# A change to a kernel

A Trainium2 kernel in raw Bass. Each change is traced through the code before it is run; then its result is given, and at the end why.

## The inputs

From the reference program:

~~~python
D_MODEL = 1024
BATCH = 1
SEQ = 256
DEPTH = 2
GRID_W = 64
CTX_LEN = 256
EPS = 1e-6
N_BRANCH = 4
BRANCH_W = 512
POOL_GROUPS = 4
POOL_GC = BRANCH_W // POOL_GROUPS
POOL_WINDOWS = (2, 4, 8, 16)
DIFF_HEADS = 4
DIFF_DH = 64
DIFF_DV = BRANCH_W // DIFF_HEADS
DIFF_QBLOCK = 128
ROPE_BASE = 10000.0
SGU_GROUPS = 4
SGU_GC = BRANCH_W // SGU_GROUPS
SGU_CHUNK = 128
NA_HEADS = 8
NA_DH = BRANCH_W // NA_HEADS
NA_WIN_R = 8
NA_WIN_C = 16
N_EXPERTS = 16
EC_CAPACITY = 2
D_EXPERT = 1024
COL_SIZES = (
    DIFF_HEADS * 2 * DIFF_DH,
    BRANCH_W,
    BRANCH_W,
    BRANCH_W,
    DIFF_HEADS * 2 * DIFF_DH,
    BRANCH_W,
    BRANCH_W,
    BRANCH_W,
    BRANCH_W,
    N_BRANCH * D_MODEL,
)
KV_COLS = sum(COL_SIZES[:4])
IN_COLS = sum(COL_SIZES)
kernel_name = "hybrid_gated_branch_dit_block"
_drawn_inputs = setup_inputs
def setup_inputs(seed: int = 0) -> dict:
    key = jax.random.key(seed)
    ks = jax.random.split(key, 24)
    nrm = lambda k, shape, s: jax.random.normal(k, shape, jnp.float32) * s
    D, L, E, F = D_MODEL, DEPTH, N_EXPERTS, D_EXPERT
    return {
        'x': nrm(ks[0], (BATCH, SEQ, D), 1.0),
        'c': nrm(ks[1], (BATCH, D), 1.0),
        'ctx': nrm(ks[2], (BATCH, CTX_LEN, D), 1.0),
        'c_ctx': nrm(ks[3], (D,), 1.0),
        'w_mod': nrm(ks[4], (L, D, 6 * D), 0.5 * D ** -0.5),
        'b_mod': nrm(ks[5], (L, 6 * D), 0.02),
        'norm1_g': 1.0 + nrm(ks[6], (L, D), 0.02),
        'norm2_g': 1.0 + nrm(ks[7], (L, D), 0.02),
        'w_in': nrm(ks[8], (L, D, IN_COLS), D ** -0.5),
        'pool_w': nrm(ks[9], (L, POOL_GROUPS, POOL_GC, POOL_GC), POOL_GC ** -0.5),
        'pool_scale': 1.0 + nrm(ks[10], (L, BRANCH_W), 0.1),
        'diff_lambda': nrm(ks[11], (L, 4, DIFF_DH), 0.1),
        'diff_subln_g': 1.0 + nrm(ks[12], (L, DIFF_DV), 0.02),
        'sgu_norm_g': 1.0 + nrm(ks[13], (L, BRANCH_W), 0.02),
        'sgu_w': nrm(ks[14], (L, SGU_GROUPS, SGU_CHUNK, SGU_CHUNK), SGU_CHUNK ** -0.5),
        'sgu_b': 1.0 + nrm(ks[15], (L, SGU_GROUPS, SGU_CHUNK), 0.1),
        'na_rpb': nrm(ks[16], (L, NA_HEADS, 2 * NA_WIN_R - 1, 2 * NA_WIN_C - 1), 0.1),
        'w_br': nrm(ks[17], (L, N_BRANCH, BRANCH_W, D), BRANCH_W ** -0.5),
        'w_out': nrm(ks[18], (L, D, D), D ** -0.5),
        'router_w': nrm(ks[19], (L, D, E), D ** -0.5),
        'moe_w1': nrm(ks[20], (L, E, D, F), D ** -0.5),
        'moe_w3': nrm(ks[21], (L, E, D, F), D ** -0.5),
        'moe_w2': nrm(ks[22], (L, E, F, D), F ** -0.5),
        'final_g': 1.0 + nrm(ks[23], (D,), 0.02),
    }
def setup_inputs(seed=0):
    import zlib
    import numpy as np
    out = dict(_drawn_inputs(seed))
    spreads = {}
    factors = {'norm1_g': 5.33,
     'norm2_g': 5.848,
     'diff_lambda': 3.451,
     'diff_subln_g': 8.0,
     'sgu_norm_g': 8.0,
     'sgu_b': 3.22,
     'na_rpb': 8.0,
     'final_g': 2.908}
    for name, (base, spread) in spreads.items():
        noise = np.random.default_rng([zlib.crc32(name.encode()), seed]).standard_normal(out[name].shape)
        drawn = base * np.exp(spread * noise) if base else spread * noise
        out[name] = __import__('jax').numpy.asarray(drawn.astype(out[name].dtype))
    for name, factor in factors.items():
        out[name] = (out[name] * factor).astype(out[name].dtype)
    return out
~~~

## The kernel

This version passes the check below. Parts that the changes do not touch are left out, as marked.

~~~python
import math
from contextlib import ExitStack
import numpy as np
import concourse.bass as bass
from concourse import mybir
D = 1024
T = 256
L = 2
GRID_W = 64
NBR = 4
E = 16
CAP = 2 * T // E
# ... lines 13 to 16 left out
KD = D // 128
MQ = 256
PQ = D // MQ
NEG = -1.0e30
NSLOT = 6
ESLOT = 12
EXTRA = NSLOT // 2
GROUPS = [("su", "f", 3584), ("sv", "t", 4096), ("pz", "f", 3072), ("dk", "f", 0), ("dv", "t", 512),
# ... lines 25 to 75 left out
class Signal:
    def __init__(self, sem, per_layer):
        self.sem, self.per_layer = sem, per_layer
    def at(self, layer, count):
        return self.sem, sum(self.per_layer[:layer]) + count
# ... lines 81 to 89 left out
def w_units(l):
    units, later, nw, na, nt = [], [], 0, 0, 0
    for i, (name, kind, col) in enumerate(GROUPS):
        wide = name in KV or streams(l) == 2
        tiles = 4 if wide else 2
        for ch in range(4):
# ... lines 96 to 100 left out
            else:
                units.append(dict(kind="part", name=name, ch=ch, q=q, banks=[(nw + m) % 4 for m in range(tiles)]))
                if ch == 3:
                    for m in range(tiles):
                        nt += m < tiles - 1
                        units.append(dict(kind="tile", name=name, m=m, q=q, bank=(nw + m) % 4, last=m == tiles - 1,
# ... lines 107 to 120 left out
def splits_here(u):
    return u["kind"] == "w" or (u["kind"] == "part" and u["ch"] < 3) or (u["kind"] == "tile" and u["last"])
# ... lines 123 to 141 left out
def mod_steps(l):
    first = [(l, q) for q in range(3 * PQ, 5 * PQ)] + ([(l + 1, q) for q in range(2 * PQ)] if l + 1 < L else [])
    second = [(l, q) for q in range(2 * PQ, 3 * PQ)] + [(l, q) for q in range(5 * PQ, 6 * PQ)]
    return first, second
def merge_steps(l):
    first, second = mod_steps(l)
    half, slots = NBR * KD // 2, attention_slots(l)
    steps = []
    for n in range(2 * half):
# ... lines 151 to 153 left out
        todo, start, at_ = (first, 0, n) if n < half else (second, len(first), n - half)
# ... lines 155 to 168 left out
def build(nc, A, out):
# ... lines 170 to 175 left out
    with ctx:
# ... lines 177 to 180 left out
        def counter(name):
            return ctx.enter_context(nc.semaphore(name))
        ring = sb("ring", [128, NSLOT, 1024])
        x = sb("x", [128, 4, D])
# ... lines 185 to 232 left out
        mT = [x_flat[:, :].rearrange("p (k t) -> p k t", k=KD), x_flat[:, 2 * D:].rearrange("p (k t) -> p k t", k=KD)]
        g1b = unit_of(6).rearrange("p (a b) -> p a b", a=2)
        htmp = unit_of(6).rearrange("p (a b) -> p a b", a=4)
        g2r = unit_of(7)[:, 0:D]
        xn = work[:, 0:8, :].rearrange("p (m a) b -> p m (a b)", m=4)
        xT = work[:, 0:8, :].rearrange("p (m a) b -> p m (a b)", m=4)
        sq_junk = nab_all[:, 2048:3072]
        espace = [arena[:, 0, :], arena[:, 1, :], arena[:, 2, :], arena[:, 3, :], nab_all[:, 0:2048],
                  arena[:, 4, :], arena[:, 5, :], e_wr[:, 0, :], e_wr[:, 1, :], e_h[:, 0, :], e_h[:, 1, :], e_h[:, 2, :]]
        xspace = [ring[:, 2 * e:2 * e + 2, :].rearrange("p a b -> p (a b)") for e in range(EXTRA)]
        xsT = unit_of(6)[:, 0:1024].rearrange("p (a b) -> p a b", a=KD)
        hid = unit_of(6)[:, 1024:2048]
        sil = unit_of(7)[:, 1024:2048]
        toks = sil
        hidT = e_h[:, 3, 0:1024].rearrange("p (a b) -> p a b", a=KD)
        ysb = e_h[:, 3, 1024:2048]
        combT = nab_all[:, 2048:2560].rearrange("p (a b) -> p a b", a=4)
        selg = nab_all[:, 2560:3072].rearrange("p (a b) -> p a b", a=4)
        afT = unit_of(6)[0:32, 0:256]
        afR = unit_of(6)[0:32, 256:768].rearrange("p (a b) -> p a b", a=2)
        top = unit_of(6)[0:32, 768:800]
        fin_out = unit_of(0, 1)
        fin_gain = unit_of(1)[:, 0:D]
        ident = cst[:, C_ID:C_ID + 128]
        cosT, sinT = cst[:, C_COS:C_COS + T], cst[:, C_SIN:C_SIN + T]
        iota1 = cst[:, C_IOTA:C_IOTA + CAP]
        ss, ms, rstd = small[:, 0:4], small[:, 4:8], small[:, 8:12]
        half = small[:, 12:16]
        nmx = small[:, 16:20].rearrange("p (a b) -> p a b", a=2)
        rs = small[:, 20:24].rearrange("p (a b) -> p a b", a=2)
        rr = small[:, 24:32].rearrange("p (a b) -> p a b", a=4)
        lam = small[:, 32:40]
        subg = small[:, 40:41]
        oss, oms, orstd = small[:, 44:48], small[:, 48:52], small[:, 52:56]
        vst = small[:, 56:80].rearrange("p (a b) -> p a b", a=4)
        vmv = small[:, 80:88].rearrange("p (a b) -> p a b", a=4)
        vms, vrstd = small[:, 88:92], small[:, 92:96]
        rmx, rsum, rinv = small[:, 128:132], small[:, 132:136], small[:, 136:140]
        p_t = work[:, 0:4, :].rearrange("p (a b) c -> p a b c", a=2)
        at = work[:, 4:6, :]
        on = work[:, 6, :]
        sgt = work[:, 7:9, :]
        mix_tmp = lambda c: unit_of(7)[:, 1024 + 512 * (c % 2):1536 + 512 * (c % 2)]
        NT = [2 * streams(l) for l in range(L)]
        norms = [(0, 0, 2), (0, 1, streams(0)), (1, 0, 2), (1, 1, streams(1)), (2, 0, 1)]
        loaded = [counter(f"slot_loaded{i}") for i in range(NSLOT)]
        e_loaded = [counter(f"expert_loaded{i}") for i in range(ESLOT)]
# ... lines 280 to 285 stand in the diff
        bias_loaded = counter("bias_loaded")
        bias_masked = signal("bias_masked", 1, 1)
        half_ready = counter("half_ready")
        cond_ready = counter("cond_ready")
        MOD0 = 2 * PQ
        MODS = [len(mod_steps(l)[0]) + len(mod_steps(l)[1]) for l in range(L)]
        MS = [MOD0 + MODS[0], MODS[1]]
        mod_half = signal("mod_half", *MS)
        mod_sum = signal("mod_sum", *MS)
        mod_part = signal("mod_part", *MS)
        mod_cols = signal("mod_cols", 3, 1)
        mod_ready = signal("mod_ready", 3, 1)
        MODULATED = [(0, 1), (0, 3), (0, 2), (1, 1)]
        NGB = [PQ * streams(l) + PQ for l in range(L)]
        gate_bc = signal("gate_bc", *NGB)
        gate_rows = signal("gate_rows", *NGB)
        NN = [2 * n for _, _, n in norms]
        sq_done = signal("sq_done", *NN)
        rstd_done = signal("rstd_done", *[n for _, _, n in norms[:4]], 2)
        xn_ready = signal("xn_ready", *NN)
        xt_ready = signal("xt_ready", 8, 8)
        tmp_act = signal("tmp_act", 4, 4)
        tmp_dve = signal("tmp_dve", 4, 4)
        h_hi = signal("h_hi", 8, 8)
        h_lo = signal("h_lo", 8, 8)
        w_hi = signal("w_hi", NC_ALL, NC_ALL)
        w_lo = signal("w_lo", NC_ALL, NC_ALL)
        chunk_sum = signal("chunk_sum", NC_ALL, NC_ALL)
        rw_scaled = signal("rw_scaled", 1, 1)
        WU = [w_units(l) for l in range(L)]
        aux_sum = signal("aux_sum", *[sum(u["kind"] in AUX for u in us) for us, _ in WU])
        tile_sum = signal("tile_sum", *[max(u.get("sums", 0) for u in us) for us, _ in WU])
        w_act = signal("w_act", *[n["act"] for _, n in WU])
        w_dve = signal("w_dve", *[n["dve"] for _, n in WU])
        dve_step = counter("dve_step")
        pool_step = counter("pool_step")
        lam_prod = signal("lam_prod", 1, 1)
        lam_exp = signal("lam_exp", 1, 1)
        lam_ready = signal("lam_ready", 1, 1)
        pooled = signal("pooled", 4, 4)
        v_stats = signal("v_stats", 1, 1)
        v_rstd = signal("v_rstd", 1, 1)
        v_norm = signal("v_norm", *NT)
        BL = [attention_blocks(l) for l in range(L)]
        NB = [len(b) for b in BL]
        TU = [tr_units(l) for l in range(L)]
        scores = signal("scores", *NB)
# ... lines 333 to 335 left out
        tr_made = signal("tr_made", *[len(u) for u, _ in TU])
        at_act = signal("at_act", *[n["act"] for _, n in TU])
        at_dve = signal("at_dve", *[n["dve"] for _, n in TU])
# ... lines 339 to 356 left out
        x_back = counter("x_back")
# ... lines 358 to 366 left out
        shift_copied = signal("shift_copied", 1, 1)
        logitsT = signal("logitsT", 1, 1)
        logitsT_copied = signal("logitsT_copied", 1, 1)
        logits = signal("logits", 1, 1)
        logits_ready = signal("logits_ready", 1, 1)
        r_max = signal("r_max", 1, 1)
        r_exp = signal("r_exp", *NT)
        aff_ready = signal("aff_ready", 1, 1)
        affT_made = signal("affT_made", 1, 1)
        mask_ready = signal("mask_ready", 1, 1)
        maskT_made = signal("maskT_made", 1, 1)
        maskT_ready = signal("maskT_ready", 1, 1)
        count_made = signal("count_made", 1, 1)
        place_ready = signal("place_ready", 1, 1)
        GE = [128 // (CAP * streams(l)) for l in range(L)]
        NP = [E // g for g in GE]
        def packs(name, n0, n1):
            return signal(name, n0 * NP[0], n1 * NP[1])
        sel_ready = packs("sel_ready", 2, 1)
        selg_ready = packs("selg_ready", 2, 1)
        gathered = packs("gathered", 2, 2)
        tok_act = packs("tok_act", 1, 1)
        tok_dve = packs("tok_dve", 1, 1)
        xs_made = packs("xs_made", 2, 2)
        xs_mul = packs("xs_mul", 4, 2)
        xs_ready = packs("xs_ready", 4, 2)
        combT_made = packs("combT_made", 1, 1)
        combT_ready = packs("combT_ready", 1, 1)
        h1_sum = packs("h1_sum", 1, 1)
        h3_sum = packs("h3_sum", 1, 1)
        sil_ready = packs("sil_ready", 2, 2)
        hid_ready = packs("hid_ready", 2, 2)
        hidT_made = packs("hidT_made", 2, 2)
        hidT_act = packs("hidT_act", 1, 1)
        hidT_dve = packs("hidT_dve", 1, 1)
        y_sum = packs("y_sum", 1, 1)
        y_ready = packs("y_ready", 2, 2)
        comb_sum = packs("comb_sum", 2 * NT[0], 2 * NT[1])
        comb_x = packs("comb_x", 2 * NT[0], 2 * NT[1])
        fin_scaled = counter("fin_scaled")
        fin_act = counter("fin_act")
        fin_dve = counter("fin_dve")
        out_stored = counter("out_stored")
        e_uses = [len(range(s, 12 * E - EXTRA, ESLOT)) for s in range(ESLOT)]
        def e_place(n, first):
            if first and ESLOT <= n < ESLOT + EXTRA:
                return n - ESLOT, None, None
            if not first or n >= ESLOT:
                n -= EXTRA
            return None, n % ESLOT, n // ESLOT
        MERGE = [merge_steps(l) for l in range(L)]
        items, item_at = [], {}
        def item(kind, l, idx, release):
            item_at[kind, l, idx] = (len(items) % NSLOT, len(items) // NSLOT)
            items.append((kind, l, idx, release))
        def branch_items(n):
            if n < HALF - 1:
                return [n]
            return [n, n + 1] if n == HALF - 1 else [m for m in (n + 1,) if m < NM]
        def mod_item(l, n, half_):
            item("mod", l, 2 * n + half_, (mod_sum if half_ else mod_half).at(l, n + 1))
        for n in range(MOD0):
            mod_item(0, n, 0)
            mod_item(0, n, 1)
        for l in range(L):
            for q in range(NW + 2):
                item("chunk", l, q, w_lo.at(l, q + 1))
            done = MOD0 if l == 0 else 0
            for u in MERGE[l]:
                for m_, half_ in u["mod"][:-1]:
                    mod_item(l, done + m_, half_)
                item("chunk", l, NW + u["n"] + 2, w_lo.at(l, NW + u["n"] + 3))
                for m_, half_ in u["mod"][-1:]:
                    mod_item(l, done + m_, half_)
                for n in branch_items(u["n"]):
                    item("br", l, n, projs.at(l, n + 1) if n < HALF else wbr_lo.at(l, n - HALF + 1))
            for k in range(2, KD):
                item("chunk", l, NW + NM + k, w_lo.at(l, NW + NM + k + 1))
        def mod_of(l, n):
            if l == 0:
                if n < MOD0:
                    return 0, n
                n -= MOD0
            first, second = mod_steps(l)
            return (first + second)[n]
        block = ctx.enter_context(nc.Block())
        def tr_banks(l):
            if l == 0:
                return [(s, kp) for s in range(2) for kp in range(4)]
            return [(s, kp) for kp in range(4) for s in range(2)]
        def mod_pairs(l):
            order = tr_banks(l)
            return [(s, kp, order.index((s, kp))) for kp in range(4) for s in range(2)]
        def mod_bank(l, n):
            return 5 + n % 2 if l == 0 and n < MOD0 else 7
        def logits_bank(l):
            return 2 if NT[l] == 4 else 4
        def pool_adds(l):
            return 2 * NT[l] - 4
        def own(u, a, d):
# ... lines 467 to 474 left out
        def _(sync):
            w_mod_v = A["w_mod"].rearrange("l (k p) n -> l p k n", p=128)
            w_in_v = A["w_in"].rearrange("l (k p) n -> l p k n", p=128)
            w_br_v = A["w_br"].rearrange("l i (k p) n -> l i p k n", p=128)
            w_out_v = A["w_out"].rearrange("l (k p) n -> l k p n", p=128)
            experts = [A[n].rearrange("l e (j p r) n -> l (e j) p (r n)", p=128, r=2)
                       for n in ("moe_w1", "moe_w3", "moe_w2")]
            def load_items(lo, hi):
                for n in range(lo, hi):
                    kind, l, idx, _ = items[n]
                    if n >= NSLOT:
                        sync.wait_ge(*items[n - NSLOT][3])
                    dst = ring[:, n % NSLOT, :]
                    if kind == "mod":
                        ml, q = mod_of(l, idx // 2)
                        k0 = idx % 2 * (KD // 2)
                        src = w_mod_v[ml, :, k0:k0 + KD // 2, q * MQ:(q + 1) * MQ]
                        dst = dst.rearrange("p (k n) -> p k n", k=KD // 2)
                    elif kind == "br":
                        p, v = idx // KD, idx % KD
                        src = w_br_v[l, MERGE_ORDER[p], :, :, v * 128:(v + 1) * 128]
                        dst = dst[:, 0:512].rearrange("p (k n) -> p k n", k=4)
                    elif idx < NW:
                        _, form, c = GROUPS[idx // 4]
                        ch = idx % 4
                        if form == "f":
                            src = w_in_v[l, :, :, c + ch * 128:c + (ch + 1) * 128]
                            dst = dst.rearrange("p (k n) -> p k n", k=KD)
                        else:
                            src = w_in_v[l, :, 2 * ch:2 * ch + 2, c:c + 512]
                            dst = dst.rearrange("p (k n) -> p k n", k=2)
                    elif idx < NW + NM:
                        n_ = idx - NW
                        c = GATE_COL + MERGE_ORDER[n_ // KD] * D + (n_ % KD) * 128
                        src = w_in_v[l, :, :, c:c + 128]
                        dst = dst.rearrange("p (k n) -> p k n", k=KD)
                    else:
                        src = w_out_v[l, idx - NW - NM]
                    sync.dma_start(dst, src).then_inc(loaded[n % NSLOT], 16)
            sync.dma_start(stay[:, :], A["stay"]).then_inc(consts_loaded, 16)
            sync.dma_start(cst[:, :], A["cst"]).then_inc(consts_loaded, 16)
            sync.dma_start(bm[:, :, :], A["b_mod"].rearrange("l (a b) -> a l b", b=MQ)).then_inc(consts_loaded, 16)
            load_items(0, 4)
            sync.dma_start(x[:, 0:2, :], A["x"].rearrange("o (m p) d -> p (o m) d", p=128)).then_inc(x_loaded, 16)
            sync.dma_start(x[:, 2:4, :], A["ctx"].rearrange("o (m p) d -> p (o m) d", p=128)).then_inc(x_loaded, 16)
            at_item = 4
            for l in range(L):
                end = max(n for n, it in enumerate(items) if it[1] == l) + 1
# ... lines 523 to 532 stand in the diff
                                if extra is not None:
                                    if extra == 0:
                                        for m in range(end - NSLOT, end):
                                            sync.wait_ge(*items[m][3])
                                    sync.dma_start(xspace[extra], src)\
                                        .then_inc(extra_loaded[extra], 16)
                                else:
                                    sync.wait_ge(e_freed[s], i * G + (l * (e_uses[s] + 1) + 1 + turn))
                                    sync.dma_start(espace[s], src)\
# ... lines 542 to 549 stand in the diff
            out_v = out.rearrange("o (m p) d -> p (o m) d", p=128)
            for m in range(2):
                sync.wait_ge(fin_act, m + 1)
                sync.wait_ge(fin_dve, m + 1)
                sync.dma_start(out_v[:, m, :], fin_out[:, m * D:(m + 1) * D]).then_inc(out_stored, 16)
            sync.wait_ge(out_stored, 32)
        @block.tensor
        def _(pe):
            def mm(o, a, b, first, last):
                return nc.tensor.matmul(o, a, b, start=first, stop=last)
            def take(key):
                slot, use = item_at[key]
                pe.wait_ge(loaded[slot], 16 * (use + 1))
                return ring[:, slot, :]
            def three(o, wh, wl, ah, al, first, last, weights_move):
                if weights_move:
                    mm(o, ah, wh, first, False)
                    mm(o, ah, wl, False, False)
                    return mm(o, al, wh, False, last)
                mm(o, wh, ah, first, False)
                mm(o, wh, al, False, False)
                return mm(o, wl, ah, False, last)
            bc = [0, 0]
            def mod_post(l, n):
                ml, q = mod_of(l, n)
                part, ch = q // PQ, q % PQ
                pe.wait_ge(*mod_part.at(l, n + 1))
                if part % 3 == 2:
                    for s in range(streams(ml) if part == 2 else 1):
                        if bc[l] >= 2:
                            pe.wait_ge(*gate_rows.at(l, bc[l] - 1))
                        if part == 5 and streams(ml) == 2:
                            pick = cst[:, C_SELY:C_SELY + 128]
                        else:
                            pick = cst[:, C_SELR + 128 * s:C_SELR + 128 * s + 128]
                        mm(PS[:, bc[l] % 2, 0:MQ], pick, modp[:, n % 2, :], True, True).then_inc(gate_bc.sem, 1)
                        bc[l] += 1
                else:
                    for c in range(MQ // 128):
                        col = 256 + 32 * (part // 3) + 2 * ((part % 3) * KD + ch * (MQ // 128) + c)
                        half_row = modp[:, n % 2, c::2] if part > 2 else modp[:, n % 2, c * 128:(c + 1) * 128]
                        i = mm(PS[:, 7, col:col + 2], half_row,
                               cst[:, C_SELC:C_SELC + 2], True, True)
                    if part % 3 == 1 and ch == PQ - 1:
                        i.then_inc(mod_cols.sem, 1)
            def mod_chunk(l, n, half_):
                ml, q = mod_of(l, n)
# ... lines 597 to 622 left out
            def transposes(l, banks):
                for s, kp in banks:
                    pe.wait_ge(*xn_ready.at(2 * l, 2 * s + 2))
                    for kk in range(2):
                        for j in range(2):
                            k = 2 * kp + kk
                            i = nc.tensor.transpose(PS[:, 4 * s + kp, kk * T + j * 128:kk * T + (j + 1) * 128],
# ... lines 630 to 642 left out
            for l in range(L):
                NS = streams(l)
# ... lines 645 to 652 left out
                for u in units:
                    if u["kind"] == "tile":
                        held[u["bank"]] = u
                        continue
                    if u["kind"] == "part":
                        q = u["q"]
                        pe.wait_ge(*w_lo.at(l, q + 1))
                        for m, bank in enumerate(u["banks"]):
                            if u["ch"] == 0:
                                free(bank)
                            for kk in range(2):
                                k = 2 * u["ch"] + kk
                                i = three(PS[:, bank, :], wr[:, q % 2, 0, kk * 512:(kk + 1) * 512],
                                          wr[:, q % 2, 1, kk * 512:(kk + 1) * 512], hTr[:, 0, k, m * 128:(m + 1) * 128],
# ... lines 667 to 671 left out
                        continue
# ... lines 673 to 724 left out
                def turn(u):
# ... lines 726 to 733 left out
                def values(b):
# ... lines 735 to 742 left out
                    c = slice(h * 128, (h + 1) * 128)
                    for kt in range(nkt):
                        keys = slice(kt * 128, (kt + 1) * 128)
                        if kind == "diff":
                            i = mm(PS[:, 4, c], at[:, mine[0]["t"] % 2, keys], region["dv"][:, m0 + kt, c],
                                   kt == 0, kt == nkt - 1)
                            continue
# ... lines 750 to 762 left out
                def attention(slot):
# ... lines 764 to 773 left out
                    for u in tr:
                        if u["slot"] == slot and u["kind"] == "p":
                            turn(u)
                done = MOD0 if l == 0 else 0
                for u in MERGE[l]:
                    n, j, v = u["n"], NW + u["n"], u["v"]
                    for what, arg in unit_events(u):
# ... lines 781 to 791 left out
                        elif what == "proj":
# ... lines 793 to 800 left out
                            for k in range(4):
                                c = slice(k * 128, (k + 1) * 128)
# ... lines 803 to 818 left out
                for s in range(7):
                    pe.sem_inc(e_freed[s], 1)
# ... lines 821 to 852 left out
                for s in range(7, ESLOT):
                    pe.sem_inc(e_freed[s], 1)
# ... lines 855 to 894 left out
                pe.wait_ge(*aff_ready.at(l, 1))
                for j in range(2):
                    i = nc.tensor.transpose(PS[0:NS * E, 1, j * 128:(j + 1) * 128],
                                            aff[:, j, 0:NS, :].rearrange("p a b -> p (a b)"), ident)
                i.then_inc(affT_made.sem, 1)
                pe.wait_ge(*mask_ready.at(l, 1))
                for j in range(2):
                    i = nc.tensor.transpose(PS[:, 2, j * 32:j * 32 + NS * E], afR[0:NS * E, 0, j * 128:(j + 1) * 128],
                                            cst[0:NS * E, C_ID:C_ID + NS * E])
                i.then_inc(maskT_made.sem, 1)
                pe.wait_ge(*maskT_ready.at(l, 1))
                mm(PS[:, 3, 0:NS * E], cst[:, C_TRI:C_TRI + 128], msk[:, 0, 0:NS * E], True, True)
                mm(PS[:, 3, 32:32 + NS * E], cst[:, C_ONE:C_ONE + 128], msk[:, 0, 0:NS * E], True, False)
                mm(PS[:, 3, 32:32 + NS * E], cst[:, C_TRI:C_TRI + 128], msk[:, 1, 0:NS * E], False, True)\
                    .then_inc(count_made.sem, 1)
                G, R = GE[l], CAP * NS
                W = G * CAP
                def when(sig, n, k, i):
                    sem, val = sig.at(l, k)
                    pe.wait_ge(sem, i * n + val)
                def gather(i):
                    when(sel_ready, NS, NS, i)
                    for h in range(2):
                        for j in range(2):
                            for s in range(NS):
                                m = 2 * s + j
                                ins = nc.tensor.matmul(PS[s * W:(s + 1) * W, 6 + h, :], selp[:, m * W:(m + 1) * W],
                                                       xn[:, m, h * 512:(h + 1) * 512], start=(j == 0), stop=(j == 1),
                                                       tile_position=(0, s * W))
                        ins.then_inc(gathered.sem, 1)
                def turn_tokens(i):
                    for bk, copied in enumerate((tok_act, tok_dve)):
                        when(copied, 1, 1, i)
                        for k4 in range(4):
                            ins = nc.tensor.transpose(PS[:, 2 + bk, k4 * 128:(k4 + 1) * 128],
                                                      paired(toks, 4 * bk + k4), ident)
                        ins.then_inc(xs_made.sem, 1)
                def turn_weights(i):
                    when(selg_ready, NS, NS, i)
                    for m in range(NT[l]):
                        ins = nc.tensor.transpose(PS[:, 6, m * 128:(m + 1) * 128], selg[:, m, :], ident)
                    ins.then_inc(combT_made.sem, 1)
                def turn_hidden(i):
                    when(hid_ready, 2, 2, i)
                    for bk in range(2):
                        for k4 in range(4):
                            k = 4 * bk + k4
# ... lines 942 to 948 stand in the diff
                    for j in range(4):
                        for g in range(G):
                            extra, s, turn_ = e_place(n + g, first)
                            if extra is not None:
                                pe.wait_ge(extra_loaded[extra], 16 * (l + 1))
                            else:
# ... lines 955 to 960 stand in the diff
                                    space = espace[s] if extra is None else xspace[extra]
                                    ins = nc.tensor.matmul(
                                        PS[g * R:(g + 1) * R, bank + h, :], src[:, k, g * R:(g + 1) * R],
                                        space[:, kk * D + h * 512:kk * D + (h + 1) * 512],
                                        start=(k == 0), stop=(k == KD - 1), tile_position=(0, g * R))
                                    if kk == 1 and h == 1 and not (j == 3 and g == G - 1):
                                        ins.then_inc(e_freed[s] if extra is None else extra_used, 1)
                        n += G
                    ins.then_inc(done_.sem, 1)
                    when(done_, 1, 1, i)
                    pe.sem_inc(e_freed[e_place(n - 1, first)[1]], 1)
                def combine(i):
                    when(combT_ready, 1, 1, i)
                    for c in range(2 * NT[l]):
                        m, h = c // 2, c % 2
                        if c < 2:
                            when(y_ready, 2, c + 1, i)
                        else:
                            when(comb_x, 2 * NT[l], c - 1, i)
                        mm(PS[:, 6 + c % 2, :], combT[:, m, :], ysb[:, h * 512:(h + 1) * 512], True, True)\
                            .then_inc(comb_sum.sem, 1)
                def pack(i, first, last):
                    when(xs_ready, 2 * NS, 2 * NS, i)
                    expert(i, first, 0)
                    if not first:
                        combine(i - 1)
                    expert(i, first, 1)
                    if not first:
                        when(comb_x, 2 * NT[l], 2 * NT[l], i - 1)
                    if not last:
                        gather(i + 1)
                    turn_hidden(i)
                    if not last:
                        turn_tokens(i + 1)
# ... lines 995 to 1001 stand in the diff
                pack(0, True, False)
                with pe.Fori(1, NP[l] - 1) as i:
                    pack(i, False, False)
                pack(NP[l] - 1, False, True)
                combine(NP[l] - 1)
                pe.wait_ge(*comb_x.at(l, 2 * NT[l] * NP[l]))
        @block.scalar
        def _(act):
            act.wait_ge(consts_loaded, 48)
            act.wait_ge(cond_ready, 1)
            nc.scalar.activation(cond[:, :, 0:2], stay[:, S_C:S_C + 16].rearrange("p (s k) -> p k s", s=2),
                                 ACT.Silu).then_inc(cond_ready, 1)
            def high(l, j):
                if j >= NC_ALL:
                    return
                slot, use = item_at["chunk", l, j]
                act.wait_ge(loaded[slot], 16 * (use + 1))
                if j >= 2:
                    act.wait_ge(*chunk_sum.at(l, j - 1))
                nc.scalar.activation(wr[:, j % 2, 0, :], ring[:, slot, :], ACT.Copy).then_inc(w_hi.sem, 1)
            def square(nn, m, written):
                if written is not None:
                    sig, layer, before = written
                    act.wait_ge(*sig.at(layer, before + 2 * m + 2))
                nc.scalar.activation(sil if nn % 2 == 0 else sq_junk, x[:, m, :], ACT.Square, accum_out=ss[:, m:m + 1])\
                    .then_inc(sq_done.sem, 1)
                act.wait_ge(*sq_done.at(nn, m + 1))
            def squares(nn, n_streams, written=None):
                for m in range(2 * n_streams):
                    square(nn, m, written)
            def modulate(l):
                act.wait_ge(*mod_ready.at(*MODULATED[l]))
                pairs = mod_pairs(l)
                def part_high(t):
                    if t % 2:
                        act.wait_ge(*tmp_dve.at(l, t // 2 + 1))
                    else:
                        act.wait_ge(*tmp_act.at(l, t // 2 + 1))
                    s, kp, _ = pairs[t]
                    nc.scalar.activation(hTr[:, 0, 2 * kp:2 * kp + 2, s * T:(s + 1) * T],
                                         htmp[:, t % 4, :].rearrange("p (k t) -> p k t", k=2), ACT.Copy)\
                        .then_inc(h_hi.sem, 1)
                for t in range(0, len(pairs), 2):
                    s, kp, turned = pairs[t]
                    act.wait_ge(*xt_ready.at(l, turned + 1))
                    if t >= 4:
                        act.wait_ge(*h_lo.at(l, t - 3))
                    for kk in range(2):
                        k = 2 * kp + kk
                        ins = nc.scalar.activation(htmp[:, t % 4, kk * T:(kk + 1) * T],
                                                   PS[:, 4 * s + kp, kk * T:(kk + 1) * T],
# ... lines 1053 to 1060 left out
            for l in range(L):
                NS = streams(l)
                tok = NS * T
                squares(2 * l, 2, (comb_x, l - 1, 2 * NT[l - 1] * (NP[l - 1] - 1)) if l else None)
# ... lines 1065 to 1071 left out
                for u in units:
# ... lines 1073 to 1075 left out
                    if u.get("by") != "act":
                        continue
                    bank = PS[:, u["bank"], :]
                    if u["kind"] == "pool":
# ... lines 1080 to 1083 left out
                        continue
                    if u["kind"] == "tile":
                        act.wait_ge(*(chunk_sum.at(l, u["q"] + 1) if u["last"] else tile_sum.at(l, u["sums"])))
# ... lines 1087 to 1102 left out
                def attention(i_):
                    for u in tr:
                        if u["slot"] == i_ and u["kind"] == "o":
                            _, s, qt, _ = blocks[4 * u["g"]]
# ... lines 1107 to 1139 left out
                    elif (i_ - 5) % 4 == 0 and 0 <= g < NG[l]:
                        _, s, qt, _ = blocks[4 * g]
# ... lines 1142 to 1147 left out
                def gate_rows_of(m_):
                    ml, q = mod_of(l, done + m_)
                    part, c = q // PQ, slice(q % PQ * MQ, (q % PQ + 1) * MQ)
# ... lines 1151 to 1235 left out
                def pack(i, last):
# ... lines 1237 to 1240 left out
                    if not last:
# ... lines 1242 to 1250 left out
                with act.Fori(0, NP[l] - 1) as i:
                    pack(i, False)
                pack(NP[l] - 1, True)
            squares(4, 1, (comb_x, L - 1, 2 * NT[L - 1] * (NP[L - 1] - 1)))
            for m in range(2):
                act.wait_ge(*rstd_done.at(4, m + 1))
                act.wait_ge(fin_scaled, m + 1)
                o_ = fin_out[:, m * D:m * D + 512]
                nc.scalar.activation(o_, o_, ACT.Copy, scale=rstd[:, m:m + 1]).then_inc(fin_act, 1)
        @block.gpsimd
        def _(pool):
# ... lines 1262 to 1278 left out
            def norm_roots(nn, n_streams):
                for s in range(n_streams):
                    pool.wait_ge(*sq_done.at(nn, 2 * s + 2))
                    c = slice(2 * s, 2 * s + 2)
                    inverse_root(ss[:, c], ms[:, c], rstd[:, c], 2, 1.0 / D, rstd_done.sem)
# ... lines 1284 to 1287 left out
            for l in range(L):
                NS = streams(l)
# ... lines 1290 to 1338 left out
            for m in range(2):
                pool.wait_ge(*sq_done.at(4, m + 1))
                inverse_root(ss[:, m:m + 1], ms[:, m:m + 1], rstd[:, m:m + 1], 1, 1.0 / D, rstd_done.sem)
        @block.vector
        def _(dve):
# ... lines 1344 to 1348 left out
            def low(l, j):
                if j >= NC_ALL:
                    return
                slot, _ = item_at["chunk", l, j]
# ... lines 1353 to 1374 left out
            def modulate(l):
                dve.wait_ge(*mod_ready.at(*MODULATED[l]))
                pairs = mod_pairs(l)
                def part_low(t):
                    s, kp, _ = pairs[t]
# ... lines 1380 to 1384 left out
                for t in range(1, len(pairs), 2):
# ... lines 1386 to 1389 left out
                    for kk in range(2):
                        k = 2 * kp + kk
                        ins = nc.vector.tensor_scalar(htmp[:, t % 4, kk * T:(kk + 1) * T],
                                                      PS[:, 4 * s + kp, kk * T:(kk + 1) * T],
# ... lines 1394 to 1408 left out
            for l in range(L):
                NS = streams(l)
# ... lines 1411 to 1431 left out
                for u in units:
# ... lines 1433 to 1435 left out
                    if u.get("by") == "dve":
# ... lines 1437 to 1458 left out
                        else:
                            if u["kind"] == "tile":
                                dve.wait_ge(*(chunk_sum.at(l, u["q"] + 1) if u["last"] else tile_sum.at(l, u["sums"])))
# ... lines 1462 to 1517 left out
                def attention(i_):
# ... lines 1519 to 1531 left out
                    for u in tr:
                        if u["slot"] != i_ or u["by"] != "dve":
                            continue
# ... lines 1535 to 1553 left out
                def projection_low(n):
                    if n >= NM:
                        return
                    slot, _ = item_at["br", l, n]
# ... lines 1558 to 1566 left out
                for u in MERGE[l]:
# ... lines 1568 to 1573 left out
                    for (what, arg), after in zip(events, events[1:] + [(None, None)]):
# ... lines 1575 to 1578 left out
                        elif what == "proj":
# ... lines 1580 to 1584 left out
                            first = u["p"] == 0
                            dst = mT[l][:, v, :] if first else sgt[:, n % 2, 0:tok]
# ... lines 1587 to 1590 left out
                            if first:
# ... lines 1592 to 1685 left out
                def picks(s):
                    return selp[:, s * 2 * G * CAP:(s + 1) * 2 * G * CAP].rearrange("p (j g c) -> p j g c", j=2, g=G)
                def select(i):
                    for s in range(NS):
                        pl = place[:, :, s, ds(i * G, G)].unsqueeze(3).broadcast_to([128, 2, G, CAP])
                        io = iota1.unsqueeze(1).unsqueeze(1).broadcast_to([128, 2, G, CAP])
                        nc.vector.tensor_tensor(picks(s), pl, io, ALU.is_equal).then_inc(sel_ready.sem, 1)
                def select_weights(i):
                    when(sel_ready, NS, NS, i)
                    for s in range(NS):
                        af = aff[:, :, s, ds(i * G, G)].unsqueeze(3).broadcast_to([128, 2, G, CAP])
                        sg = selg[:, 2 * s:2 * s + 2, :].rearrange("p j (g s c) -> p j g s c", g=G, s=NS)[:, :, :, s, :]
# ... lines 1698 to 1701 left out
                def token_modulate(i):
                    c = 0
                    for bk in range(2):
                        when(xs_made, 2, bk + 1, i)
                        for s in range(NS):
                            o = xsT[:, 4 * bk:4 * bk + 4, :].rearrange("p k (g s c) -> p k g s c", g=G, s=NS)[:, :, :, s, :]
                            src = PS[:, 2 + bk, :].rearrange("p (k s g c) -> p k s g c", k=4, s=NS, g=G)[:, :, s, :, :]
                            ga = modA[:, 1, s, 4 * bk:4 * bk + 4].unsqueeze(2).unsqueeze(2).broadcast_to([128, 4, G, CAP])
                            sh = modB[:, 1, s, 4 * bk:4 * bk + 4].unsqueeze(2).unsqueeze(2).broadcast_to([128, 4, G, CAP])
# ... lines 1711 to 1720 left out
                def pack(i, first, last):
                    if not first:
                        when(combT_made, 1, 1, i - 1)
                    select_weights(i)
                    if not last:
                        when(selg_ready, NS, NS, i)
                        select(i + 1)
                    if not first:
# ... lines 1729 to 1734 left out
                    if not last:
# ... lines 1736 to 1740 left out
                    if not last:
# ... lines 1742 to 1746 left out
                G = GE[l]
# ... lines 1748 to 1751 left out
                with dve.Fori(1, NP[l] - 1) as i:
                    pack(i, False, False)
                pack(NP[l] - 1, False, True)
                add_combined(NP[l] - 1)
                dve.wait_ge(*comb_x.at(l, 2 * NT[l] * NP[l]))
            dve.wait_ge(consts_loaded, 64)
            for m in range(2):
                nc.vector.tensor_tensor(fin_out[:, m * D:m * D + 512], x[:, m, 0:512], fin_gain[:, 0:512], ALU.mult)\
                    .then_inc(fin_scaled, 1)
                dve.wait_ge(*rstd_done.at(4, m + 1))
                nc.vector.scalar_tensor_tensor(out=fin_out[:, m * D + 512:(m + 1) * D], in0=x[:, m, 512:1024],
                                               scalar=rstd[:, m:m + 1], in1=fin_gain[:, 512:1024], op0=ALU.mult,
                                               op1=ALU.mult).then_inc(fin_dve, 1)
def layout(inputs):
# ... lines 1766 to 1771 left out
    for l in range(L):
# ... lines 1773 to 1782 left out
        for n, part in enumerate((0, 1, 3, 4)):
            b = S_B + KD * (4 * l + n)
            v = a["b_mod"][l, part * D:(part + 1) * D]
# ... lines 1786 to 1791 left out
def kernel(**inputs):
# ... lines 1793 to 1798 left out
    out = nc.dram_tensor("out", (1, T, D), mybir.dt.float32, kind="ExternalOutput").ap()
# ... lines 1800 to 1802 left out
~~~

## The check

Each version is built for the chip and then run in the instruction-level simulator with its race detector on. The run must end, and the outputs must be finite and agree with the reference within bounds. A version can fail by a data race, a semaphore race, a deadlock, NaN or inf, wrong values, a read of memory that it has not written, or a refusal by the build. The simulator fills memory that was never written with NaN and refuses most reads of bytes that still belong to an earlier tile.

## Change 1, to the kernel above

~~~diff
--- before.py
+++ after.py
@@ -280,6 +280,7 @@
         e_freed = [counter(f"expert_freed{i}") for i in range(ESLOT)]
         extra_loaded = [counter(f"extra_loaded{i}") for i in range(EXTRA)]
         extra_used = counter("extra_used")
+        last_loaded = [counter(f"last_half_loaded{g}") for g in range(4)]
         consts_loaded = counter("consts_loaded")
         x_loaded = counter("x_loaded")
         par_loaded = counter("par_loaded")
@@ -523,10 +524,20 @@
                 load_items(at_item, end)
                 at_item = end
                 G = GE[l]
-                def load_pack(i, first):
+                def load_pack(i, first, last=False):
                     n = 0
                     for w in experts:
                         for j in range(4):
+                            if last and n == 11 * G:
+                                for r in range(2):
+                                    for g in range(G):
+                                        _, s, turn = e_place(n + g, first)
+                                        if r == 0:
+                                            sync.wait_ge(e_freed[s], i * G + (l * (e_uses[s] + 1) + 1 + turn))
+                                        c = slice(r * D, (r + 1) * D)
+                                        sync.dma_start(espace[s][:, c], w[l, i * (G * 4) + (g * 4 + j), :, c])\
+                                            .then_inc(last_loaded[g] if r else e_loaded[s], 16)
+                                continue
                             for g in range(G):
                                 src = w[l, ds(i * (G * 4) + (g * 4 + j), 1), :, :].rearrange("k p n -> p (k n)")
                                 extra, s, turn = e_place(n, first)
@@ -542,8 +553,9 @@
                                         .then_inc(e_loaded[s], 16)
                                 n += 1
                 load_pack(0, True)
-                with sync.Fori(1, NP[l]) as i:
+                with sync.Fori(1, NP[l] - 1) as i:
                     load_pack(i, False)
+                load_pack(NP[l] - 1, False, True)
                 sync.wait_ge(extra_used, EXTRA * (l + 1))
             sync.wait_ge(e_freed[1], L * (e_uses[1] + 1))
             sync.dma_start(fin_gain, A["final_g"]).then_inc(consts_loaded, 16)
@@ -942,7 +954,7 @@
                             ins = nc.tensor.transpose(PS[:, bk, k4 * 128:(k4 + 1) * 128],
                                                       paired(hid, k), ident)
                         ins.then_inc(hidT_made.sem, 1)
-                def expert(i, first, w):
+                def expert(i, first, w, last=False):
                     bank, done_ = ((0, h1_sum), (2, h3_sum), (4, y_sum))[w]
                     src = xsT if w < 2 else hidT
                     n = 4 * G * w
@@ -955,6 +967,9 @@
                                 pe.wait_ge(e_loaded[s], i * (16 * G) + 16 * (l * e_uses[s] + turn_ + 1))
                         for kk in range(2):
                             k = 2 * j + kk
+                            if last and w == 2 and k == KD - 1:
+                                for g in range(G):
+                                    pe.wait_ge(last_loaded[g], 16 * sum(g < GE[ll] for ll in range(l + 1)))
                             for h in range(2):
                                 for g in range(G):
                                     extra, s, _ = e_place(n + g, first)
@@ -995,7 +1010,7 @@
                     turn_weights(i)
                     when(hidT_act, 1, 1, i)
                     when(hidT_dve, 1, 1, i)
-                    expert(i, first, 2)
+                    expert(i, first, 2, last)
                 pe.wait_ge(*xn_ready.at(2 * l + 1, NT[l]))
                 gather(0)
                 turn_tokens(0)
~~~

### Trace

1. Hunks in order.
 - (a) `last_loaded`: four new semaphores, `last_half_loaded0..3`.
 - (b) `load_pack` gains `last`. At `n == 11 * G` it loads each expert piece as two DMAs of 1024 columns. The first increments `e_loaded[s]`, the second `last_loaded[g]`.
 - (c) `sync.Fori(1, NP[l])` becomes `Fori(1, NP[l] - 1)` plus an unrolled `load_pack(NP[l] - 1, False, True)`.
 - (d) `expert` gains `last`.
 - (e) It adds waits on `last_loaded[g]` at `w == 2`, `k == KD - 1`.
 - (f) `pack` passes `last` to `expert(i, first, 2, last)`.

2. Constants. `CAP = 2 * 256 // 16 = 32`. `streams(0)` is 2: `norms` has `streams(0)` and `NT` is twice it, `logits_bank` tests `NT[l] == 4`, and `pool_adds` is `2*NT-4`. Layer 1 is treated as one stream, since `xs_ready` is `packs(…, 4, 2)`, matching `2 * NS` increments per pack. So GE = [2, 4] and NP = [8, 4]. `last_loaded` has four entries and g is at most 3, so the index stays in range.

3. Hunk (a), semaphores. Does the total pass the 256 on the core, of which some are reserved? The printed declarations give 34 for rings, experts and extras. About 85 named ones follow up to the pack section, with the hidden declaration lines generously counted at one per line. The packs and the final ones add 25, and these four bring it to roughly 150. `Signal` carries a single `sem`. The total likely fits, even though some declarations are left out.

4. Hunk (b), which iteration takes the branch? n grows by G for each j and is 4G at the end of the first weight and 8G at the end of the second. In pack 7 of layer 0 (G=2), n = 22 occurs only at the third weight, j=3. In layer 1 (G=4), n = 44 is also the third weight, j=3. The branch runs `continue` without changing n, and no j follows. No piece is skipped: both g are covered by `n + g`, at 22,23 or 44..47.

5. Slots. `e_place(n, False)` subtracts 3.
 - Layer 0: 19, 20 give slots 7, 8, turn 1.
 - Layer 1: 41..44 give slots 5, 6, 7, 8, turn 3.
 - The PE starts w=2 at `n = 4 * G * w` = 8G and adds G per j, so j=3 has n = 11G and computes the same slots.

6. Wait on `e_freed`. Layer 0, s=7: `7*2 + (0 + 1 + 1)` = 16. The global piece number is 24*7+19 = 187 = 12*15+7, the sixteenth use of slot 7. It needs the opening credit plus fifteen releases, which is 16. Slot 8 (188) gives the same. In layer 1, slot 5 has `3*4 + (17 + 1 + 3)` = 33. Layer 0 contributed 17 (16 uses and a credit), layer 1 its credit and 15 earlier uses, total 33. Piece 144+41 = 185 = 12*15+5 confirms the fifteen. The wait stands at r=0 only; the r=1 DMA for the same slot is issued later by the same sequencer, so it is also behind that wait.

7. Could putting the r=1 halves behind the other slots' waits lock up? The r=1 DMA of g=0 needs slot 8 free in layer 1. Slot 8's previous piece is n=35, that is w=2, j=0, g=3. In layer 0 the previous pieces of slots 7 and 8 are n=10, 11, which belong to w=1. The PE releases all of these without reading any last half: the new wait is reached only at k=7. Sync therefore always reaches the r=1 loop. Nothing circular is found.

8. Source and destination. `w[l, i*(G*4) + (g*4 + j), :, c]` with i=7, G=2, j=3: indices 59 and 63. Layer 1, i=3: 51, 55, 59, 63. Sixty-four pieces exist (16 experts × 4), so it is in bounds, and it is the index formula the full load uses. The view is `p (r n)`, so c = 0:1024 is r=0 and 1024:2048 is r=1. The destination `espace[s][:, c]` is [128, 1024] fp32 with contiguous 4 KiB rows. The PE reads `space[:, kk * D + h * 512:…]`, so kk=0 lies in the first half and kk=1 in the second. The halves match. SBUF and DRAM are legal for an SP DMA without a cast.

9. Hunk (c). Trips: layer 0 loads 0, 1..6, 7; layer 1 loads 0, 1..2, 3. None is lost or doubled. `ds(int, 1)` already occurs in `load_pack(0, True)`. `w` is the loop's AP, and `c`, `r` are locals that hide nothing used later.

10. `e_loaded` counts. Is one increment of 16 per use kept? The r=0 DMA gives 16, the r=1 DMA gives 16 elsewhere. Layer 0, slot 7: the PE waits `7*32 + 16*(0 + 1 + 1)` = 256 = 16 uses × 16. Layer 1, slot 7: n=46 gives turn 3, so `3*64 + 16*(16+3+1)` = 512 = 32 × 16. Had both halves used one semaphore, one half could complete the other's count; the Trainium skill's DMA page warns that a DMA's semaphore is filled by engines that finish independently. Here the two transfers in flight have separate semaphores.

11. Hunk (e) values. `16 * sum(g < GE[ll] for ll in range(l + 1))`: layer 0, g=0,1 gives 16, and the loop stops at G=2. Layer 1: g=0,1 gives 32, g=2,3 gives 16. Increments: g=0,1 once per layer, g=2,3 only in layer 1. Equal. Could layer 1's increment satisfy layer 0's wait? Layer 1's tail load waits for e_freed values that the PE reaches long after passing layer 0's wait, so no.

12. Position of the wait. It stands before `for h in range(2)` at k=7, so every kk=1 read of columns 1024..2047 for all g follows it. Reads of kk=0 follow the e_loaded wait at j=3. For j<3 the whole piece was loaded by one DMA. The condition `last` is true for `pack(NP[l] - 1, False, True)`, the one pack sync splits; w=0 and w=1 keep the default False. PSUM start and stop flags remain at k==0 and k==7, so the accumulation in banks 4 and 5 is unchanged.

13. Reuse of the bytes afterwards. Slots are released on the kk=1, h=1 matmul, after the last_loaded wait; the final g is released by `pe.sem_inc` behind `when(done_, 1, 1, i)`. `ins.then_inc(done_.sem, 1)` is on the last matmul. Slots 7, 8 are `e_wr`, and 5, 6 are arena. Do layer 1's loads overwrite them before layer 0's half landed? Half landed → PE wait → matmul → e_freed → sync wait closes it. Later ACT or DVE writers of these bytes are partly left out, but the printed `squares` wait on comb_x, which comes after y_sum and so after the new wait. `fin_gain` lands in unit 1, waited by `e_freed[1]`; slot 1 has no split load.

14. Weighing. No fault is found. The riskiest new access is the k=7 matmul reading columns 1024..2047 of slots 5 to 8, written by the r=1 DMA. It is closed by `pe.wait_ge(last_loaded[g], 16 * sum(...))`, whose counts are exact in both layers. What remains is the left-out code for semaphore declarations and arena reuse. The forecast is a pass.

Verdict before the run: it passes the check (chance of passing: 95 in 100).

### Result

The version passed the check. It also gave the right result on a Trainium2 chip.

## Why change 1 passed

A near version failed with a semaphore race:

~~~text
SemaphoreRace: PE (I-5479) waits for semaphore $113 expert_loaded7 >= 256, which can be met by SP (I-600) (incremented it to 256) and also by SP (I-603) (incremented it to 272): on hardware the wait may pass after either.
~~~

From that version to this one:

~~~diff
--- before.py
+++ after.py
@@ -281,4 +281,5 @@
         extra_loaded = [counter(f"extra_loaded{i}") for i in range(EXTRA)]
         extra_used = counter("extra_used")
+        last_loaded = [counter(f"last_half_loaded{g}") for g in range(4)]
         consts_loaded = counter("consts_loaded")
         x_loaded = counter("x_loaded")
@@ -415,8 +416,4 @@
                 n -= EXTRA
             return None, n % ESLOT, n // ESLOT
-        def last_slots(l):
-            return [e_place(11 * GE[l] + g, False)[1] for g in range(GE[l])]
-        def halves_loaded(l, s):
-            return 16 * sum(s in last_slots(ll) for ll in range(l))
         MERGE = [merge_steps(l) for l in range(L)]
         items, item_at = [], {}
@@ -540,5 +537,5 @@
                                         c = slice(r * D, (r + 1) * D)
                                         sync.dma_start(espace[s][:, c], w[l, i * (G * 4) + (g * 4 + j), :, c])\
-                                            .then_inc(e_loaded[s], 16)
+                                            .then_inc(last_loaded[g] if r else e_loaded[s], 16)
                                 continue
                             for g in range(G):
@@ -968,11 +965,10 @@
                                 pe.wait_ge(extra_loaded[extra], 16 * (l + 1))
                             else:
-                                pe.wait_ge(e_loaded[s], i * (16 * G) + (16 * (l * e_uses[s] + turn_ + 1) + halves_loaded(l, s)))
+                                pe.wait_ge(e_loaded[s], i * (16 * G) + 16 * (l * e_uses[s] + turn_ + 1))
                         for kk in range(2):
                             k = 2 * j + kk
-                            if last and w == 2 and j == 3 and kk == 1:
+                            if last and w == 2 and k == KD - 1:
                                 for g in range(G):
-                                    _, s, turn_ = e_place(n + g, first)
-                                    pe.wait_ge(e_loaded[s], i * (16 * G) + (16 * (l * e_uses[s] + turn_ + 2) + halves_loaded(l, s)))
+                                    pe.wait_ge(last_loaded[g], 16 * sum(g < GE[ll] for ll in range(l + 1)))
                             for h in range(2):
                                 for g in range(G):
~~~

The weakest place is the last third-weight group, where each piece arrives as two DMAs into one expert slot, the second issued without a wait for the first to land. `.then_inc(last_loaded[g] if r else e_loaded[s], 16)` keeps them countable.

In layer 0, pack 7, slot 7, the wait on `e_loaded[s]` is 7·32 + 16·2 = 256, the sixteenth and last first-half or whole load of that slot in the layer. The other half is counted apart: at `k == KD - 1`, before any kk=1 read of that group, the tensor queue waits for `last_loaded[g]` to reach 16. In layer 1 the values are 32 for g=0,1 and 16 for g=2,3, equal to the increments made by then.

The near version put both halves on `e_loaded[s]`. Its message names the pair: SP I-600 takes `expert_loaded7` to 256 and SP I-603 takes it to 272, so the PE wait for 256 can be met by either. The rule is stated by the message, and the Trainium skill's page on DMA gives the ground: a DMA's 16 increments come from engines that finish independently, so two DMAs in flight on one semaphore can fill each other's count. The wait could then pass with part of the first half not landed.

The trace in hindsight. The forecast was right. Step 10 decided it: it recounted 256 and 512 for slot 7 and stated what one shared semaphore would do, which is the near version's fault. Steps 11 and 12 close the new wait's values and position. Step 2 inferred the stream counts, since `streams` is not printed. Step 3 estimated the semaphores across left-out declarations. Step 13 rested on unseen arena reuse and on an unprinted `unit_of`. The pass settles for the simulator that the semaphores fit and that this reuse is ordered; the chip run separately gave the right result.

To carry over. When one load is split into two DMAs that are in flight together and are waited for separately, check that each part has its own semaphore. Then recount both semaphores' totals for every layer and slot.
